# A change to a kernel

A Trainium2 kernel in Tile. Each change is traced through the code before it is run; then its result is given, and at the end why.

## The inputs

From the reference program:

~~~python
D_MODEL = 1024
BATCH = 1
SEQ = 128
DEPTH = 2
DEC_BATCH = 1
DEC_SEQ = 512
PAST_LEN = 128
GRID_W = 64
D_MIX = D_MODEL
M_HEADS = 4
M_DK = 32
M_DV = 64
G_HEADS = 4
G_DK = 32
G_DV = 64
G_RANK = 16
G_TAU = 16.0
A_HEADS = 8
A_DNOPE = 64
A_DROPE = 32
A_DV = 64
A_DQ = 256
A_DC = 128
A_SCALE = (A_DNOPE + A_DROPE) ** -0.5
CHUNK = 64
Q_BLOCK = 128
ROPE_BASE = 10000.0
FFN_HIDDEN = ((8 * D_MODEL + 3 * 256 - 1) // (3 * 256)) * 256
ALPHA = (2 * DEPTH) ** 0.25
BETA = (8 * DEPTH) ** -0.25
IN_SPLITS = (M_HEADS * M_DK, M_HEADS * M_DK, M_HEADS * M_DV, M_HEADS * M_DV, 4 * M_HEADS,
             G_HEADS * G_DK, G_HEADS * G_DK, G_HEADS * G_DV, G_HEADS * G_DV, 2 * G_RANK,
             A_DQ, A_DC, A_DROPE)
IN_COLS = sum(IN_SPLITS)
kernel_name = 'hybrid_mlstm_gla_mla_diffusion_step'
~~~

The reference program's inputs, by name, type and shape:

~~~text
x_prompt: float32 [1, 128, 1024]
x_sample: float32 [1, 512, 1024]
state_mlstm_C: float32 [1, 2, 2, 4, 32, 64]
state_mlstm_n: float32 [1, 2, 2, 4, 32]
state_mlstm_m: float32 [1, 2, 2, 4]
state_gla_S: float32 [1, 2, 2, 4, 32, 64]
cache_mla_ckv: float32 [1, 2, 128, 128]
cache_mla_krope: float32 [1, 2, 128, 32]
c: float32 [1, 1024]
c_ctx: float32 [1024]
w_ada: float32 [2, 1024, 6144]
b_ada: float32 [2, 6144]
w_in: float32 [2, 1024, 2000]
m_gate_b: float32 [2, 16]
m_norm_g: float32 [2, 256]
g_w2: float32 [2, 2, 16, 128]
g_b2: float32 [2, 2, 128]
g_norm_g: float32 [2, 256]
a_q_norm_g: float32 [2, 256]
a_kv_norm_g: float32 [2, 128]
a_w_uq: float32 [2, 256, 768]
a_w_ukv: float32 [2, 128, 1024]
w_out: float32 [2, 1024, 1024]
ln1_g: float32 [2, 1024]
ln1_b: float32 [2, 1024]
w_ffn_gate: float32 [2, 1024, 2816]
w_ffn_up: float32 [2, 1024, 2816]
w_ffn_down: float32 [2, 2816, 1024]
ln2_g: float32 [2, 1024]
ln2_b: float32 [2, 1024]
~~~

## The kernel

This version passes the check below. Parts that the changes do not touch are left out, as marked.

~~~python
import numpy as np
import concourse.bass as bass
import concourse.tile as tile
from concourse import mybir
F32 = mybir.dt.float32
F32R = mybir.dt.float32r
U8 = mybir.dt.uint8
AF = mybir.ActivationFunctionType
ALU = mybir.AluOpType
AX = mybir.AxisListType
PSUM = bass.MemoryType.PSUM
DRAM = bass.MemoryType.DRAM
L = 2
D = 1024
NT = 5
# ... lines 16 to 19 left out
ASC = 96 ** -0.5
CHUNKS = (8, 7, 7)
LEVELS = (64, 32, 16, 8, 4, 2, 1)
NSEG = len(LEVELS) + 2
GN = (256, 384)
GO = (0, 256)
# ... lines 26 to 28 left out
def build(nc, tc, I, O, dbg=None, layers=L, stop=None):
    V, S, P, T = nc.vector, nc.scalar, nc.gpsimd, nc.tensor
    def dma(out, in_):
        return nc.sync.dma_start(out=out, in_=in_)
    def pool(name, bufs=1, **kw):
        return tc.tile_pool(name=name, bufs=bufs, reuse_waits="tile", **kw)
    def act(out, in_, f, **kw):
        return S.activation(out=out, in_=in_, func=f, **kw)
    def tt(out, a, b, op, e=V):
        return e.tensor_tensor(out=out, in0=a, in1=b, op=op)
    def ts(out, a, s1, s2, o0, o1=None, e=V):
        if o1 is None:
            return e.tensor_scalar(out, a, s1, None, op0=o0)
        return e.tensor_scalar(out, a, s1, s2, op0=o0, op1=o1)
    def stt(out, a, s, b, o0, o1, e=V):
        return e.scalar_tensor_tensor(out=out, in0=a, scalar=s, in1=b, op0=o0, op1=o1)
    def mm(out, lhsT, rhs, start=True, stop=True):
        return T.matmul(out, lhsT, rhs, start=start, stop=stop)
    def mm3(out, a, b, start, stop):
        mm(out, a[0], b[0], start, False)
        mm(out, a[0], b[1], False, False)
        mm(out, a[1], b[0], False, stop)
# ... lines 51 to 55 left out
    ADD, SUB, MUL, MAX, MIN = ALU.add, ALU.subtract, ALU.mult, ALU.max, ALU.min
# ... lines 57 to 63 left out
    def psum(name, **tags):
        st = ExitStack()
        p = st.enter_context(tc.tile_pool(name=name, bufs=1, space=PSUM, reuse_waits="tile"))
# ... lines 67 to 71 left out
    def pt(t, name):
        p, n, w = ring[t]
        return p.tile([128, 512] if w == 1 else [128, w, 512], F32, tag=t, bufs=n, name=name)
    def pa(name="pa"):
        return pt("a", name)
    def pb(name="pb"):
        return pt("b", name)
    def pq(name="pq"):
        return pt("q", name)
    RAW, SPL, TAIL = 4, 3, 2
    def raw(name="raw"):
        return wp.tile([128, 1024], F32, tag="raw", bufs=RAW, name=name)
    def wsplit(src, n=1024, own=None):
        r = raw()
        dma(r[:, :n] if len(src.shape) == 2 else
            r[:, :n].rearrange("p (a b) -> p a b", a=src.shape[1]), src)
        p, tag, bufs = own or (wp, "w", SPL)
        h = p.tile([128, 1024], F32R, tag=tag + "h", bufs=bufs, name="wh")
        l = p.tile([128, 1024], F32R, tag=tag + "l", bufs=bufs, name="wl")
        act(h[:, :n], r[:, :n], AF.Copy)
        tt(l[:, :n], r[:, :n], h[:, :n].bitcast(F32), SUB)
        return h, l
    ident = cst.tile([128, 128], F32, name="ident")
    dma(ident, I["c_ident"])
    ones = cst.tile([128, 1], F32, name="ones")
    V.memset(ones, 1.0)
# ... lines 98 to 101 left out
    wseg = cst.tile([128, 2, NSEG * 128], F32R, name="wseg")
    def late_constants():
        dma(maskT, I["c_mask"])
        lvf = raw("lvf")[:, :160].rearrange("p (a b) -> p a b", a=5)
        dma(lvf, I["c_lvm"])
        V.tensor_copy(lvm, lvf)
        dma(dg2, I["c_dg2"])
        for d in range(2):
            V.tensor_copy(expd[:, d].rearrange("p (h x) -> p h x", h=4),
                          ident[0:64, 32 * d:32 * d + 4].unsqueeze(2).to_broadcast([64, 4, 32]))
        for d in range(2):
            for a in range(0, NSEG * 128, 576):
                r = raw()
                dma(r[:, :576], I["c_wseg"][:, d, a:a + 576])
                V.tensor_copy(wseg[:, d, a:a + 576], r[:, :576])
    cT = cst.tile([128, 8, 2], F32, name="cT")
    dma(cT, I["cT"])
    scT = cst.tile([128, 8, 32], F32, name="scT")
    V.memset(scT, 0.0)
    act(scT[:, :, 0:2], cT, AF.Silu)
    tc.keep_in_program_order(load_set(EXP_LN_SET))
    grow = dram.tile([L, 2, 2, 1024], F32, name="grow")
    xsp = dram.tile([NT, 128, 1024], F32, name="xsp")
# ... lines 125 to 152 stand in the diff
            T.transpose(tr[:, b * 128:(b + 1) * 128], rows[:, b * 128:(b + 1) * 128], ident)
        trv = tr.rearrange("p (b j c) -> p b j c", b=4, j=4)
        parts = {0: ((0, 0), (1, 2)), 1: ((2, 2),), 2: ((3, 0),)}[grp]
        for part, j0 in parts:
            V.tensor_copy(mt[:, part].rearrange("p (j b) c -> p b j c", j=2), trv[:, :, j0:j0 + 2, 0:2])
        if grp:
            j0 = 0 if grp == 1 else 2
            for j in range(2):
                dma(grow[l, grp - 1, :, j * 512:(j + 1) * 512], rows[32 * (j0 + j):32 * (j0 + j) + 2, :])
        yield
    lngb = {}
    def affine(l, which, ln):
        mt = modT[l]
        A = cst.tile([128, 8, 2], F32, tag="affA", bufs=2, name="affA")
        B = cst.tile([128, 8, 2], F32, tag="affB", bufs=2, name="affB")
        sh, sc = mt[:, 2 * which], mt[:, 2 * which + 1]
        ts(A, sc, 1.0, None, ADD)
        if ln is None:
            V.tensor_copy(B, sh)
        else:
            g = cst.tile([128, 2, 8], F32, tag="lnfm", bufs=2, name="lnfm")
            dma(g, I["ln_fm"][ln[0], :, 2 * ln[1]:2 * ln[1] + 2, :])
            gg = g[:, 0].unsqueeze(2).to_broadcast([128, 8, 2])
            bb = g[:, 1].unsqueeze(2).to_broadcast([128, 8, 2])
            tt(B, A, bb, MUL)
            tt(B, B, sh, ADD)
            tt(A, A, gg, MUL)
        return A, B
    feat = [(hp.tile([128, 8, GN[g]], F32R, name=f"h{g}"), hp.tile([128, 8, GN[g]], F32R, name=f"l{g}")) for g in range(2)]
    def hT_tiles():
        return feat
    def to_hT(z, t, AB, hT, tmp_pool):
        g, o = tcol(t)
        c = 0 if t == 0 else 1
        A, B = AB
        for hf in range(2):
            tr = pb("hTt")
            for j in range(4):
                k = hf * 4 + j
                T.transpose(tr[:, j * 128:(j + 1) * 128], z[:, k * 128:(k + 1) * 128], ident)
            tmp = tmp_pool.tile([128, 4, 128], F32, tag="hTtmp", bufs=2, name="hTtmp")
            for j in range(4):
                k = hf * 4 + j
                if j % 2:
                    act(tmp[:, j], tr[:, j * 128:(j + 1) * 128], AF.Identity, scale=A[:, k, c:c + 1], bias=B[:, k, c:c + 1])
                else:
                    ts(tmp[:, j], tr[:, j * 128:(j + 1) * 128], A[:, k, c:c + 1], B[:, k, c:c + 1], MUL, ADD)
            h, l = hT[g]
            act(h[:, hf * 4:hf * 4 + 4, o:o + 128], tmp, AF.Copy)
            tt(l[:, hf * 4:hf * 4 + 4, o:o + 128], tmp, h[:, hf * 4:hf * 4 + 4, o:o + 128].bitcast(F32), SUB)
    def rstd_small(out, a, tp, eps, n):
        pr = a.shape[0]
        ae = tp.tile([128, n], F32, tag=f"rs_a{n}", bufs=2, name="rs_a")[:pr]
        y = tp.tile([128, n], F32, tag=f"rs_y{n}", bufs=2, name="rs_y")[:pr]
        t1 = tp.tile([128, n], F32, tag=f"rs_t{n}", bufs=2, name="rs_t")[:pr]
        ts(ae, a, eps, None, ADD)
        act(y, ae, AF.Ln)
        act(y, y, AF.Exp, scale=-0.5)
        tt(t1, y, y, MUL)
        stt(t1, t1, -0.5, ae, MUL, MUL)
        stt(out, t1, 1.5, y, ADD, MUL)
    def hsplit(h, l, src):
        act(h, src, AF.Copy)
        tt(l, src, h.bitcast(F32), SUB)
    def first_units(l):
        return [(I["w_inM"][l], 112), (I["w_inA"][l, 3], 128), (I["w_inA"][l, 4], 128)]
    def mixer(l, hT, adas, pm0, ws=None):
# ... lines 220 to 232 stand in the diff
        gn = pp.tile([128, 512], F32, name="gn")
        dma(gn, I["gn"][l:l + 1, :].to_broadcast([128, 512]))
        b2 = pp.tile([128, 256], F32, name="b2")
        dma(b2, I["g_b2"][l:l + 1, :].to_broadcast([128, 256]))
        gw2 = pp.tile([96, 256], F32, name="gw2")
        dma(gw2[64:96, :], I["g_w2"][l])
        ksc = pp.tile([128, 8], F32, name="ksc")
        def weave(n):
            for _ in range(n):
                next(adas, None)
        def a_tile(src, M, evac, n=1024, wv=0, w=None, gs=(0, 1)):
            weave(wv)
            wh, wl = w or wsplit(src, n)
            wh = wh[:, :n].rearrange("p (k m) -> p k m", k=8)
            wl = wl[:, :n].rearrange("p (k m) -> p k m", k=8)
            for g in gs:
                acc = pa("acc")
                h, lo = hT[g]
                for k in range(8):
                    mm3(acc[:M, :GN[g]], (wh[:, k], wl[:, k]), (h[:, k], lo[:, k]), k == 0, k == 7)
                evac(acc[:M, :GN[g]], slice(GO[g], GO[g] + GN[g]))
        def b_quarter(q, evac, wv=0):
            ws = []
            for u in range(2):
                weave(wv)
                ws.append(wsplit(I["w_inB"][l, q, u]))
            for t in range(NT):
                g, o = tcol(t)
                h, lo = hT[g]
                acc = pa("accB")
                for k in range(8):
                    wh, wl = ws[k // 4]
                    c = slice((k % 4) * 256, (k % 4) * 256 + 256)
                    mm3(acc[:, :256], (h[:, k, o:o + 128], lo[:, k, o:o + 128]), (wh[:, c], wl[:, c]), k == 0, k == 7)
                evac(acc[:, :256], t)
        m1 = ExitStack()
        mp = m1.enter_context(pool(f"ml{l}"))
# ... lines 270 to 272 left out
        P.memset(v1[:, :, :, 64:65], 1.0)
        first = list(zip(first_units(l), ws or [wsplit(src, 8 * M) for src, M in first_units(l)], (misc, qm, km)))
        if l:
            for g in range(2):
                for (src, M), w, dst in first:
                    a_tile(src, M, lambda a, c, dst=dst: act(dst[:, c], a, AF.Copy), n=8 * M, w=w, gs=(g,))
        else:
            todo = [(g, f) for g in range(2) for f in first]
            for part in (todo[:5], todo[5:]):
                accs = [pt("aabbb"[i], "acc") for i in range(len(part))]
# ... lines 283 to 300 left out
        for dst, src, r in ((I_, 96, 0), (F_, 100, 0), (I_, 104, 32), (F_, 108, 32)):
# ... lines 302 to 307 left out
        act(e_, e_, AF.Ln, bias=1.0)
# ... lines 309 to 352 left out
        for i, (src, sc) in enumerate(((I_, -1.0), (e_, KSC), (eg, 1.0))):
            tr = pb("tokT")
# ... lines 355 to 378 left out
        for t in range(NT):
            tr = pb("kT")
# ... lines 381 to 405 left out
        for t in range(NT):
# ... lines 407 to 409 left out
            for d in range(2):
# ... lines 411 to 417 left out
                tt(Dt, Dt, maskT[:, d].unsqueeze(1).to_broadcast([128, 4, 128]), MUL, e=P)
                Dm.append(Dt)
            for p in range(2):
                sq = pq("qk")
                for hh in range(2):
                    h = 2 * p + hh
                    r = slice(32 * h, 32 * h + 32)
                    mm(sq[:, hh, 0:128], km[r, c], qm[r, c])
                for d in range(2):
                    tt(Dm[d][:, 2 * p:2 * p + 2], Dm[d][:, 2 * p:2 * p + 2], sq[:, :, 0:128], MUL)
            for d in range(2):
                o = pb("hnum")
                if t:
                    j = t if d == 0 else 5 - t
                    mm(o[:, :260], qi[:, d, (t - 1) * 128:t * 128], CS[d, j].rearrange("p h v -> p (h v)"), True, False)
                for h in range(4):
                    mm(o[:, h * 65:(h + 1) * 65], Dm[d][:, h], v1[:, t, h], not t, not t or h == 3)
                act(hr[:, d], o[:, :260].rearrange("p (h v) -> p h v", h=4), AF.Copy)
            dn = mp.tile([128, 2, 4, 1], F32, tag="dn", bufs=2, name="dn")
            stt(dn, hr[:, :, :, 64:65], -1.0, hr[:, :, :, 64:65], MUL, MAX)
            tt(dn, dn, tok[:, 2, t].unsqueeze(3), MAX)
            V.reciprocal(dn, dn)
            hs = mp.tile([128, 4, 64], F32, tag="hs", bufs=2, name="hs")
            tt(hr[:, :, :, 0:64], hr[:, :, :, 0:64], dn.to_broadcast([128, 2, 4, 64]), MUL)
            tt(hs, hr[:, 0, :, 0:64], hr[:, 1, :, 0:64], ADD)
            mean = mp.tile([128, 4], F32, tag="mean", bufs=2, name="mean")
            V.tensor_reduce(mean, hs, AX.X, ADD)
            ts(mean, mean, -1.0 / 64, None, MUL)
            hc = mouts[t] = pp.tile([128, 4, 64], F32, tag="hc", bufs=NT, name="hc")
            tt(hc, hs, mean.unsqueeze(2).to_broadcast([128, 4, 64]), ADD)
            act(hs, hc, AF.Square)
            V.tensor_reduce(ssq[:, t, 0], hs, AX.X, ADD)
        m1.close()
        b_quarter(1, lambda acc, t: act(gv[:, t, :], acc, AF.Copy), wv=2)
        def evs(dst, sc=1.0):
            return lambda a, c: act(dst[:, c], a, AF.Copy, scale=sc)
        a_tile(I["w_inA"][l, 5], 128, evs(qg, KSC), wv=2)
        a_tile(I["w_inA"][l, 6], 128, evs(kg), wv=2)
        g1 = ExitStack()
        gp = g1.enter_context(pool(f"gla{l}"))
        At, qh, kh = {}, {}, {}
        Stt, Sc = {}, {}
        for d in range(2):
            Sc[d] = gp.tile([128, 64], F32, name=f"Sc{d}")
            dma(Sc[d], I["sstack"][l, d])
            for j in range(1, 5):
                Stt[d, j] = gp.tile([128, 256], F32, name=f"S{d}{j}")
                if j == 1:
                    dma(Stt[d, j], I["sinit"][l, d])
# ... lines 467 to 489 stand in the diff
                    mm(ep[:, :384], lgh[:, d * 128:(d + 1) * 128], w, True, False)
# ... lines 491 to 499 stand in the diff
            V.tensor_copy(totd[:, t, 0:1], E[0][:, 7, 127:128])
            V.tensor_copy(totd[:, t, 1:2], E[1][:, 7, 0:1])
            tr = pb("khT")
# ... lines 503 to 510 stand in the diff
                k_, q_ = kg[:, c], qg[:, c]
                tt(v(Xk[:, i], 0), v(E[0][:, i], 0), v(k_, 0), MUL, e=P)
# ... lines 513 to 519 stand in the diff
                for hh in range(2):
                    h = 2 * p + hh
                    r = slice(32 * h, 32 * h + 32)
                    mm(lv[0:64, hh, 0:64], Xk[r, 0, 0:64], Xq[r, 0, 64:128])
                    mm(lv[64:128, hh, 0:64], Xk[r, 0, 64:128], Xq[r, 0, 0:64])
                    for b in range(4):
                        o = slice(32 * b, 32 * b + 32)
                        ob = slice(32 * (b ^ 1), 32 * (b ^ 1) + 32)
                        mm(lv[o, hh, 64:96], Xk[r, 1, o], Xq[r, 1, ob])
                        for i in range(2, 7):
                            mm(lv[o, hh, 32 + 32 * i:64 + 32 * i], Xk[r, i, o], Xq[r, i, o])
                        oc = slice(t * 128 + 32 * b, t * 128 + 32 * b + 32)
# ... lines 532 to 538 stand in the diff
                                      lv[:, :, 96 + 32 * i:128 + 32 * i])
                for b in range(4):
                    o = slice(32 * b, 32 * b + 32)
# ... lines 542 to 612 stand in the diff
                U = pb("U2")
                for h in range(4):
                    mm(U[32 * h:32 * h + 32, 0:64], kh[t][:, d, 32 * h:32 * h + 32], gv[:, t, 64 * h:64 * h + 64])
                if j == 0:
                    V.tensor_copy(Sout[:, d], U[:, 0:64])
                else:
                    stt(Sc[d], Sc[d], totd[:, t, d:d + 1], U[:, 0:64], MUL, ADD)
                    for h in range(4):
                        r = slice(32 * h, 32 * h + 32)
# ... lines 622 to 629 stand in the diff
                    j = t if d == 0 else 5 - t
# ... lines 631 to 637 stand in the diff
            V.tensor_reduce(ssq[:, t, 1], sqr, AX.X, ADD)
            rs = gp.tile([128, 8], F32, tag="rs8", bufs=2, name="rs8")
            a8 = gp.tile([128, 8], F32, tag="a8", bufs=2, name="a8")
            ts(a8, ssq[:, t].rearrange("p a b -> p (a b)"), 1.0 / 64, None, MUL)
            rstd_small(rs, a8, gp, 1e-6, 8)
            for i, src in enumerate((mouts[t], go)):
                for h in range(4):
                    stt(src[:, h], src[:, h], rs[:, 4 * i + h:4 * i + h + 1], gate[i, t][:, 64 * h:64 * h + 64], MUL, MUL)
# ... lines 646 to 651 stand in the diff
            for k in range(4):
                T.transpose(tr[:, k * 128:(k + 1) * 128], mixs[k // 2, t][:, (k % 2) * 128:(k % 2) * 128 + 128], ident)
            g, of = tcol(t)
            mh, ml = mixT[g]
            act(mh[:, 0:4, of:of + 128], tr.rearrange("p (k x) -> p k x", k=4), AF.Copy)
            tt(ml[:, 0:4, of:of + 128], tr.rearrange("p (k x) -> p k x", k=4),
               mh[:, 0:4, of:of + 128].bitcast(F32), SUB)
        g1.close()
        persist.close()
        pm.close()
# ... lines 662 to 713 stand in the diff
        def proj(p):
            for hh in range(2):
                Qs[2 * p + hh] = [ap.tile([96, 640], F32R, tag=f"Q{j}", bufs=3, name="Qh") for j in range(2)]
            for hh in range(2):
                h = 2 * p + hh
                for j in range(2):
                    dma(Qs[h][j][64:96, :].bitcast(F32), qr[h // 4][j][32 * (h % 4):32 * (h % 4) + 32, :].bitcast(F32))
            for g in range(2):
                acc, c = q_acc(p, g, pa("qacc"))
                for hh in range(2):
                    q = Qs[2 * p + hh]
                    hsplit(q[0][0:64, c], q[1][0:64, c], acc[64 * hh:64 * hh + 64])
            w = slice(p * 128, (p + 1) * 128)
            for cc in range(2):
                acc = pa("kacc")
                c = slice(cc * 384, (cc + 1) * 384)
                mm3(acc[:, :384], (wkv[0][:, w], wkv[1][:, w]), (ckv[0][:, c], ckv[1][:, c]), True, True)
                for hh in range(2):
                    k = Kt[(2 * p + hh) % 3]
                    hsplit(k[0][0:64, c], k[1][0:64, c], acc[64 * hh:64 * hh + 64, :384])
        def scores(h):
            q, k = Qs[h], Kt[h % 3]
            for t in range(1, NT):
                sp = pq("sp")
                for cc in range(2):
# ... lines 739 to 748 stand in the diff
            sp = pb("spp")
            for hh in range(2):
                h = 2 * p + hh
                q, k = Qs[h], Kt[h % 3]
# ... lines 753 to 764 stand in the diff
                T.transpose(tr[:, (t - 1) * 128:t * 128], Ps[h, t][:, kt * 128:(kt + 1) * 128], ident)
            PT = ap.tile([128, 512], F32, tag="PT", bufs=6, name="PT")
            if kt % 2:
                V.tensor_copy(PT, tr)
            else:
                act(PT, tr, AF.Copy)
# ... lines 771 to 800 stand in the diff
            show(f"att{p}", on)
            for g in range(2):
                mh, ml = mixT[g]
                hsplit(mh[:, 4 + p], ml[:, 4 + p], on[:, GO[g]:GO[g] + GN[g]])
        proj(0)
        scores(0)
        for p in range(4):
            scores(2 * p + 1)
            prompt_scores(p)
            PA = [ptile(2 * p, kt) for kt in range(NT)]
            if p < 3:
                proj(p + 1)
                scores(2 * p + 2)
# ... lines 814 to 819 stand in the diff
    def b_form(units, lhs, nk, evac, own=None):
        tl = [pa("accd") for _ in range(NT)]
        tail = len(units) - TAIL - (2 if own else 0)
        held = []
        for ui, (src, ks) in enumerate(units):
            wh, wl = wsplit(src, 512 * len(ks), own if own and tail <= ui < tail + 2 else None)
            if ui >= tail:
                held.append((wh, wl, ks))
                continue
            for i, k in enumerate(ks):
                c = slice(512 * i, 512 * i + 512)
                for t in range(NT):
                    mm3(tl[t], lhs(k, t), (wh[:, c], wl[:, c]), k == 0, False)
        for t in range(NT):
            for wh, wl, ks in held:
                for i, k in enumerate(ks):
                    c = slice(512 * i, 512 * i + 512)
                    mm3(tl[t], lhs(k, t), (wh[:, c], wl[:, c]), k == 0, k == nk - 1)
            evac(tl[t], t)
    def norm_rows(fp, x, t, st):
        mv = fp.tile([128, 2], F32, tag="mv", bufs=2, name="mv")
        V.bn_aggr(mv, st)
        rs = fp.tile([128, 1], F32, tag="lrs", bufs=2, name="lrs")
        rstd_small(rs, mv[:, 1:2], fp, 1e-5, 1)
        nb = fp.tile([128, 1], F32, tag="lnb", bufs=2, name="lnb")
        stt(nb, mv[:, 0:1], -1.0, rs, MUL, MUL)
        act(x, x, AF.Identity, scale=rs, bias=nb)
    def tail_half(l, mixT, xsrc, adas):
        fs = psum(f"ps_f{l}", a=(6, 1), b=(2, 1)) if l or layers == 1 else psum(f"ps_f{l}", a=(5, 1), b=(2, 1), c=(1, 1))
        fp = fs.enter_context(pool(f"ffn{l}"))
        arp[0] = fp
# ... lines 851 to 853 left out
        def bcast_rows(n):
            gt = fp.tile([128, 2, 1024], F32, tag="grow", bufs=1, name="grow")
            for c in range(2):
                dma(gt[:, c], grow[l, n, c:c + 1].to_broadcast([128, 1024]))
            lw = fp.tile([128, 2, 1024], F32, tag="lrow", bufs=1, name="lrow")
            for c in range(2):
                dma(lw[:, c], I["ln_rows"][l, 2 * n + c:2 * n + c + 1].to_broadcast([128, 1024]))
            return gt, lw
        def evac_to_x(gt, hf, first, stats):
            def f(acc, t):
                c = slice(hf * 512, hf * 512 + 512)
                tmp = fp.tile([128, 512], F32, tag="etmp", bufs=2, name="etmp")
                tt(tmp, acc, gt[:, 0 if t == 0 else 1, c], MUL)
                if first:
                    stt(x[t][:, c], x[t][:, c], ALPHA, tmp, MUL, ADD)
                else:
                    tt(x[t][:, c], x[t][:, c], tmp, ADD)
                if stats is not None:
                    V.bn_stats(stats[t][:, hf], x[t][:, c])
# ... lines 873 to 886 left out
        AB = affine(l, 1, (l, 0))
        hh = hT_tiles()
# ... lines 889 to 896 left out
        for hf in range(2):
# ... lines 898 to 907 left out
        for ci, nm_ in enumerate(CHUNKS):
# ... lines 909 to 949 left out
            if last:
                tc.keep_in_program_order(load_set(EXP_LN_SET))
                if l + 1 < layers:
                    AB = affine(l + 1, 0, (l, 1))
# ... lines 954 to 982 left out
    for t in range(NT):
        r = p0.tile([128, 1024], F32, tag="xrow", bufs=NT, name="xrow")
        dma(r, xin(t))
        for hf in range(2):
            tr = pb("hTt")
# ... lines 988 to 994 left out
    for hf in range(2):
        acc = pq("ada")
        bias = p0.tile([64, 512], F32, tag="adab", bufs=2, name="adab")
# ... lines 998 to 1005 left out
        rows = p0.tile([64, 512], F32, tag="adar", bufs=2, name="adar")
# ... lines 1007 to 1045 left out
def _consts():
# ... lines 1047 to 1072 left out
    c["c_rope"] = np.stack([np.tile(cos, (4, 1)), np.tile(sin, (4, 1))], 1)
    return c
def layout(x):
# ... lines 1076 to 1082 left out
    sp = np.cumsum((128, 128, 256, 256, 16, 128, 128, 256, 256, 32, 256, 128, 32))[:-1]
    mq, mk, mv, mo, mg, gq, gk, gv, gg, ga, acq, ackv, akr = np.split(w, sp, axis=2)
# ... lines 1085 to 1107 left out
    nope, rope = uq[..., :64].reshape(L, 2, 128, 512), uq[..., 64:]
# ... lines 1109 to 1141 left out
    I = {k: nc.dram_tensor(k, v.shape, mybir.dt.from_np(v.dtype), kind="ExternalInput").ap() for k, v in arrays.items()}
# ... lines 1143 to 1156 left out
~~~

## The check

Each version is built for the chip and then run in the instruction-level simulator with its race detector on. The run must end, and the outputs must be finite and agree with the reference within bounds. A version can fail by a data race, a semaphore race, a deadlock, NaN or inf, wrong values, a read of memory that it has not written, or a refusal by the build. The simulator fills memory that was never written with NaN and refuses most reads of bytes that still belong to an earlier tile. Tile gives a tile its slot at its first write; tiles of one tag take their slots in the order in which the code first writes them, while other ready work may be reordered; a deadlock over slots is found when the kernel is built.

## Change 1, to the kernel above

~~~diff
--- before.py
+++ after.py
@@ -125,28 +125,24 @@
     modT = {}
     arp = {}
     def araw(name):
-        return arp[0].tile([128, 1024], F32, tag="araw", bufs=2, name=name)
+        return arp[0].tile([128, 512], F32, tag="araw", bufs=3, name=name)
     def ada(l, grp):
         if l not in modT:
             modT[l] = cst.tile([128, 4, 8, 2], F32, name=f"modT{l}")
         mt = modT[l]
         acc = pt("c", "ada")
         for k in range(8):
-            rs = []
-            for hf in range(2):
-                r = araw("araw") if grp or l or (2 * k + hf) % 3 == 2 else raw()
-                dma(r, I["w_ada"][l, k * 128:(k + 1) * 128, grp * 2048 + hf * 1024: grp * 2048 + (hf + 1) * 1024])
-                rs.append(r)
             for j in range(4):
-                mm(acc[32 * j:32 * j + 32, :], scT[:, k, :], rs[j // 2][:, (j % 2) * 512:(j % 2) * 512 + 512],
-                   k == 0, k == 7)
+                r = araw("araw")
+                dma(r, I["w_ada"][l, k * 128:(k + 1) * 128, grp * 2048 + j * 512: grp * 2048 + (j + 1) * 512])
+                mm(acc[32 * j:32 * j + 32, :], scT[:, k, :], r, k == 0, k == 7)
             if k < 7:
                 yield
-        bias = araw("adab")[:, :512]
+        bias = araw("adab")
         for j in range(4):
             dma(bias[32 * j:32 * j + 32, :],
                 I["b_ada"][l:l + 1, grp * 2048 + j * 512: grp * 2048 + (j + 1) * 512].to_broadcast([32, 512]))
-        rows = araw("adar")[:, :512]
+        rows = araw("adar")
         tt(rows, acc, bias, ADD)
         tr = pt("c", "adaT")
         for b in range(4):
@@ -220,13 +216,14 @@
         pm = pm0 if l == 0 else psum(f"ps_m{l}", q=(1, 2), a=(2, 1), b=(4, 1))
         lat = ExitStack()
         pr = lat.enter_context(pool(f"lat{l}", side="right"))
-        akv = pr.tile([128, 640], F32, name="akv")
         misc = pr.tile([112, 640], F32, name="misc")
         cq = (pr.tile([128, 2, 640], F32R, name="cqh"), pr.tile([128, 2, 640], F32R, name="cql"))
         ckv = (pr.tile([128, 768], F32R, name="ckvh"), pr.tile([128, 768], F32R, name="ckvl"))
         persist = ExitStack()
         pp = persist.enter_context(pool(f"persist{l}"))
         arp[0] = pp
+        acq = [pp.tile([128, 640], F32, name=f"acq{i}") for i in range(2)]
+        akv = pp.tile([128, 640], F32, name="akv")
         qg = pp.tile([128, 640], F32, name="qg")
         kg = pp.tile([128, 640], F32, name="kg")
         gv = pp.tile([128, NT, 256], F32, name="gv")
@@ -467,23 +464,44 @@
                 else:
                     P.memset(Stt[d, j], 0.0)
         totd = gp.tile([128, NT, 2], F32, name="totd")
+        gate, mixs = {}, {}
+        for t in range(NT):
+            for q in range(2):
+                gate[q, t] = gp.tile([128, 256], F32, name=f"gate{q}{t}")
+        def evg(q):
+            def f(acc, t):
+                e = gate[q, t]
+                act(e, acc, AF.Exp, scale=-1.0)
+                act(e, e, AF.Ln, bias=1.0)
+                act(e, e, AF.Exp, scale=-1.0)
+                if q:
+                    tt(e, acc, e, MUL)
+                tt(e, e, gn[:, q * 256:(q + 1) * 256], MUL, e=P)
+            return f
+        Sout = gp.tile([128, 2, 64], F32, name="Sout")
+        for t in range(NT):
+            qh[t] = gp.tile([128, 2, 128], F32, name=f"qh{t}")
+            kh[t] = gp.tile([128, 2, 128], F32, name=f"kh{t}")
+            At[t] = gp.tile([128, 4, 128], F32, name=f"At{t}")
+        g2 = ExitStack()
+        gi = g2.enter_context(pool(f"glat{l}"))
         for t in (0, 1, 4, 2, 3):
             c = slice(t * 128, (t + 1) * 128)
             z = pb("z")
             mm(z[:, :256], misc[64:96, c], gw2[64:96, :])
-            zb = gp.tile([128, 256], F32, tag="zb", bufs=2, name="zb")
-            ze = gp.tile([128, 256], F32, tag="ze", bufs=1, name="ze")
+            zb = gi.tile([128, 256], F32, tag="zb", bufs=2, name="zb")
+            ze = gi.tile([128, 256], F32, tag="ze", bufs=1, name="ze")
             tt(zb, z[:, :256], b2, ADD)
             stt(ze, zb, -1.0, zb, MUL, MIN)
             act(ze, ze, AF.Exp)
             act(ze, ze, AF.Ln, bias=1.0)
             stt(zb, zb, 0.0, ze, MIN, SUB)
-            lgh = gp.tile([128, 256], F32R, tag="lgh", bufs=1, name="lgh")
-            lgl = gp.tile([128, 256], F32R, tag="lgl", bufs=1, name="lgl")
+            lgh = gi.tile([128, 256], F32R, tag="lgh", bufs=1, name="lgh")
+            lgl = gi.tile([128, 256], F32R, tag="lgl", bufs=1, name="lgl")
             hsplit(lgh, lgl, zb)
             E = []
             for d in range(2):
-                Ed = gp.tile([128, NSEG, 128], F32, tag="E", bufs=3, name=f"E{d}")
+                Ed = gi.tile([128, NSEG, 128], F32, tag="E", bufs=3, name=f"E{d}")
                 for s3 in range(3):
                     ep = pb("ep")
                     w = wseg[:, d, s3 * 384:(s3 + 1) * 384]
@@ -491,9 +509,7 @@
                     mm(ep[:, :384], lgl[:, d * 128:(d + 1) * 128], w, False, True)
                     act(Ed[:, 3 * s3:3 * s3 + 3], ep[:, :384].rearrange("p (a b) -> p a b", a=3), AF.Exp, scale=1.0 / 16)
                 E.append(Ed)
-            qh[t] = gp.tile([128, 2, 128], F32, tag="qh", bufs=NT, name="qh")
-            kh[t] = gp.tile([128, 2, 128], F32, tag="kh", bufs=NT, name="kh")
-            kx = gp.tile([128, 2, 128], F32, tag="kx", bufs=1, name="kx")
+            kx = gi.tile([128, 2, 128], F32, tag="kx", bufs=1, name="kx")
             for d in range(2):
                 tt(kx[:, d], kg[:, c], E[d][:, 8], MUL)
                 tt(qh[t][:, d], qg[:, c], E[d][:, 7], MUL)
@@ -503,8 +519,8 @@
             for d in range(2):
                 T.transpose(tr[:, d * 128:(d + 1) * 128], kx[:, d], ident)
             act(kh[t], tr[:, :256].rearrange("p (d x) -> p d x", d=2), AF.Copy)
-            Xk = gp.tile([128, 7, 128], F32, tag="Xk", bufs=1, name="Xk")
-            Xq = gp.tile([128, 7, 128], F32, tag="Xq", bufs=1, name="Xq")
+            Xk = gi.tile([128, 7, 128], F32, tag="Xk", bufs=1, name="Xk")
+            Xq = gi.tile([128, 7, 128], F32, tag="Xq", bufs=1, name="Xq")
             for i, hw in enumerate(LEVELS):
                 def v(a, half):
                     return a.rearrange("p (n s h) -> p n s h", s=2, h=hw)[:, :, half]
@@ -513,7 +529,7 @@
                 tt(v(Xk[:, i], 1), v(E[1][:, i], 1), v(k_, 1), MUL, e=P)
                 tt(v(Xq[:, i], 1), v(E[0][:, i], 1), v(q_, 1), MUL)
                 tt(v(Xq[:, i], 0), v(E[1][:, i], 0), v(q_, 0), MUL)
-            A = At[t] = gp.tile([128, 4, 128], F32, tag="At", bufs=NT, name="At")
+            A = At[t]
             for p in range(2):
                 lv = pq("lv")
                 hs2 = slice(2 * p, 2 * p + 2)
@@ -532,7 +548,7 @@
                         mm(lv[o, hh, 256:288], kg[r, oc], qg[r, oc])
                 act(A[0:64, hs2, 64:128], lv[0:64, :, 0:64], AF.Copy)
                 act(A[64:128, hs2, 0:64], lv[64:128, :, 0:64], AF.Copy)
-                ac = gp.tile([128, 2, 32], F32, tag="ac", bufs=2, name="ac")
+                ac = gi.tile([128, 2, 32], F32, tag="ac", bufs=2, name="ac")
                 tt(ac, lv[:, :, 256:288], dg2.unsqueeze(1).to_broadcast([128, 2, 32]), MUL)
                 for i in range(5):
                     V.copy_predicated(ac, lvm[:, i].unsqueeze(1).to_broadcast([128, 2, 32]),
@@ -542,71 +558,101 @@
                     ob = slice(32 * (b ^ 1), 32 * (b ^ 1) + 32)
                     act(A[o, hs2, ob], lv[o, :, 64:96], AF.Copy)
                     P.tensor_copy(A[o, hs2, o], ac[o])
-        gate, mixs = {}, {}
-        def evg(q):
-            def f(acc, t):
-                e = gate[q, t] = gp.tile([128, 256], F32, tag="gate", bufs=10, name="gate")
-                act(e, acc, AF.Exp, scale=-1.0)
-                act(e, e, AF.Ln, bias=1.0)
-                act(e, e, AF.Exp, scale=-1.0)
-                if q:
-                    tt(e, acc, e, MUL)
-                tt(e, e, gn[:, q * 256:(q + 1) * 256], MUL, e=P)
-            return f
         b_quarter(2, evg(0), wv=2)
         b_quarter(3, evg(1), wv=2)
-        agn = pr.tile([128, 3], F32, name="agn")
+        agn = pp.tile([128, 3], F32, name="agn")
         dma(agn, I["agn"][l])
-        sq = [pr.tile([128, 640], F32, tag="sq2", bufs=2, name="sq2") for _ in range(2)]
-        def evq(i):
+        ts(agn[:, 0:2], agn[:, 0:2], ASC, None, MUL)
+        srcs = (acq[0], acq[1], akv)
+        def evlat(i):
             def f(a, c):
-                act(cq[0][:, i, c], a, AF.Copy, scale=agn[:, i:i + 1])
-                stt(cq[1][:, i, c], a, agn[:, i:i + 1], cq[0][:, i, c].bitcast(F32), MUL, SUB)
-                act(sq[i][:, c], a, AF.Square)
+                act(srcs[i][:, c], a, AF.Copy)
             return f
-        def evkv(a, c):
-            act(akv[:, c], a, AF.Copy)
-        a_tile(I["w_inA"][l, 2], 128, evkv, wv=2)
-        a_tile(I["w_inA"][l, 0], 128, evq(0), wv=2)
-        a_tile(I["w_inA"][l, 1], 128, evq(1), wv=2)
+        for i in range(3):
+            a_tile(I["w_inA"][l, i], 128, evlat(i), wv=2)
         ssp = pa("ssp")
-        def ssum(i, a):
+        for i in range(3):
+            sq = pp.tile([128, 640], F32, tag="sq2", bufs=1, name="sq2")
+            act(sq, srcs[i], AF.Square)
             for t in range(NT):
-                mm(ssp[:, 5 * i + t:5 * i + t + 1], a[:, t * 128:(t + 1) * 128], ones[:, 0:1])
-        ssum(0, sq[0])
-        ssum(1, sq[1])
-        sqk = pr.tile([128, 640], F32, tag="sq2", bufs=2, name="sq2")
-        act(sqk, akv, AF.Square)
-        ssum(2, sqk)
-        ra_ = pr.tile([128, 10], F32, name="ra_")
+                mm(ssp[:, 5 * i + t:5 * i + t + 1], sq[:, t * 128:(t + 1) * 128], ones[:, 0:1])
+        ra_ = pp.tile([128, 10], F32, name="ra_")
         V.tensor_copy(ra_[:, 0:5], ssp[:, 0:5])
         tt(ra_[:, 0:5], ra_[:, 0:5], ssp[:, 5:10], ADD)
         ts(ra_[:, 0:5], ra_[:, 0:5], 1.0 / 256, None, MUL)
         ts(ra_[:, 5:10], ssp[:, 10:15], 1.0 / 128, None, MUL)
-        rr = pr.tile([128, 10], F32, name="rr")
-        rstd_small(rr, ra_, pr, 1e-6, 10)
-        rq = pr.tile([128, 2, NT], F32, name="rq")
-        ts(rq[:, 0], rr[:, 0:5], ASC, None, MUL)
-        ts(rq[:, 1], rr[:, 0:5], -ASC, None, MUL)
-        for t0, n in ((0, 4), (4, 1)):
-            R_ = pa("Rb")
-            for i in range(n):
-                T.transpose(R_[:, i * 128:(i + 1) * 128],
-                            rr[:, 5 + t0 + i:6 + t0 + i].to_broadcast([128, 128]), ident)
-            c = slice(t0 * 128, (t0 + n) * 128)
-            stt(akv[:, c], akv[:, c], agn[:, 2:3], R_[:, :n * 128], MUL, MUL)
-        nc_ = pr.tile([128, 128], F32, name="nc_")
+        rr = pp.tile([128, 10], F32, name="rr")
+        rstd_small(rr, ra_, pp, 1e-6, 10)
+        for j in range(2):
+            for t0, n in ((0, 4), (4, 1)):
+                R_ = pa("Rb")
+                for i in range(n):
+                    T.transpose(R_[:, i * 128:(i + 1) * 128],
+                                rr[:, 5 * j + t0 + i:5 * j + 1 + t0 + i].to_broadcast([128, 128]), ident)
+                c = slice(t0 * 128, (t0 + n) * 128)
+                for i in ((0, 1), (2,))[j]:
+                    stt(srcs[i][:, c], srcs[i][:, c], agn[:, i:i + 1], R_[:, :n * 128], MUL, MUL)
+        for i in range(2):
+            hsplit(cq[0][:, i], cq[1][:, i], acq[i])
+        nc_ = pp.tile([128, 128], F32, name="nc_")
         dma(nc_, I["ckvT"][l])
         for dst, src in ((slice(0, 128), akv[:, 0:128]), (slice(128, 256), nc_), (slice(256, 768), akv[:, 128:640])):
             hsplit(ckv[0][:, dst], ckv[1][:, dst], src)
         tr = pa("ckT")
         T.transpose(tr[:, 0:128], akv[:, 0:128], ident)
         T.transpose(tr[:, 128:160], misc[0:32, 0:128], ident[0:32, 0:32])
-        cko = pr.tile([128, 160], F32, name="cko")
+        cko = pp.tile([128, 160], F32, name="cko")
         V.tensor_copy(cko, tr[:, 0:160])
         dma(O["ckv"][l], cko[:, 0:128])
         dma(O["kr"][l], cko[:, 128:160])
-        Sout = gp.tile([128, 2, 64], F32, name="Sout")
+        g2.close()
+        lat2 = ExitStack()
+        qp = lat2.enter_context(pool(f"qr{l}", side="right"))
+        qr = [[qp.tile([128, 640], F32R, name=f"qr{r}{i}") for i in range(2)] for r in range(2)]
+        Vt = qp.tile([128, 6, 512], F32, name="Vt")
+        krs = [qp.tile([32, 768], F32R, name=f"krs{j}") for j in range(2)]
+        kc = qp.tile([32, 128], F32, name="kc")
+        dma(kc, I["krT"][l])
+        cs = [pp.tile([128, 640], F32, tag="sq2", bufs=1, name="cs")[:, 0:512], akv[:, 0:512]]
+        for i in range(2):
+            dma(cs[i], I["c_rope"][:, i])
+        kr, krt = misc[0:32, 128:640], misc[32:64, 128:640]
+        tt(kr, kr, cs[0][0:32], MUL)
+        tt(krt, krt, cs[1][32:64], MUL)
+        tt(kr, kr, krt, ADD)
+        for c, src in ((slice(0, 128), misc[0:32, 0:128]), (slice(128, 256), kc), (slice(256, 768), kr)):
+            hsplit(krs[0][:, c], krs[1][:, c], src)
+        wuq = [wsplit(I["w_uq"][l, k]) for k in range(2)]
+        def q_acc(m, g, acc):
+            c = slice(GO[g], GO[g] + GN[g])
+            w = slice(m * 128, (m + 1) * 128)
+            for k in range(2):
+                mm3(acc[:, :GN[g]], (wuq[k][0][:, w], wuq[k][1][:, w]), (cq[0][:, k, c], cq[1][:, k, c]), k == 0, k == 1)
+            return acc[:, :GN[g]], c
+        wkv = wsplit(I["w_ukv"][l])
+        def rope_part(r, m, dst):
+            for g in range(2):
+                ac_, c = q_acc(m, g, pa("racc"))
+                act(dst[:, c], ac_, AF.Copy)
+        def rope(r):
+            a, b = acq
+            rope_part(r, 4 + r, a)
+            yield
+            rope_part(r, 6 + r, b)
+            tt(a[:, 128:640], a[:, 128:640], cs[0], MUL)
+            tt(b[:, 128:640], b[:, 128:640], cs[1], MUL)
+            tt(a[:, 128:640], a[:, 128:640], b[:, 128:640], ADD)
+            hsplit(qr[r][0], qr[r][1], a)
+            yield
+        def vals():
+            for kt in range(6):
+                acc = pa("vacc")
+                c = slice(kt * 128, (kt + 1) * 128)
+                mm3(acc, (ckv[0][:, c], ckv[1][:, c]), (wkv[0][:, 512:1024], wkv[1][:, 512:1024]), True, True)
+                act(Vt[:, kt], acc, AF.Copy)
+                yield
+        from itertools import chain
+        prep = chain(rope(0), vals(), rope(1))
         for j in range(0, 4):
             for d in range(2):
                 t = pos2tile(d, j)
@@ -622,8 +668,9 @@
                         P.tensor_copy(Stt[d, j + 1][r, 64 * h:64 * h + 64], Sc[d][r])
                 if j == 0:
                     dma(O["S"][l, d].rearrange("h d v -> (h d) v"), Sout[:, d])
-        gos = {}
         for t in range(NT):
+            next(prep, None)
+            next(prep, None)
             o = pb("go")
             if t:
                 for d in range(2):
@@ -631,7 +678,7 @@
                     mm(o[:, :256], qh[t][:, d], Stt[d, j], d == 0, False)
             for h in range(4):
                 mm(o[:, 64 * h:64 * h + 64], At[t][:, h], gv[:, t, 64 * h:64 * h + 64], not t, not t or h == 3)
-            go = gos[t] = gp.tile([128, 4, 64], F32, tag="go", bufs=NT, name="go")
+            go = qh[t].rearrange("p d (a v) -> p (d a) v", a=2)
             V.tensor_copy(go, o[:, :256].rearrange("p (h v) -> p h v", h=4))
             sqr = gp.tile([128, 4, 64], F32, tag="sqr", bufs=1, name="sqr")
             act(sqr, go, AF.Square)
@@ -646,6 +693,8 @@
                 show(f"mix{i}{t}", src)
                 mixs[i, t] = src.rearrange("p h v -> p (h v)")
         weave(100)
+        for _ in prep:
+            pass
         mixT = hT_tiles()
         for t in range(NT):
             tr = pb("mxT")
@@ -662,52 +711,11 @@
         pm = psum(f"ps_a{l}", q=(2, 2), a=(1, 1), b=(2, 1), o=(1, 1))
         at = ExitStack()
         ap = at.enter_context(pool(f"att{l}"))
-        qr = [[ap.tile([128, 640], F32R, name=f"qr{r}{i}") for i in range(2)] for r in range(2)]
-        Vt = ap.tile([128, 6, 512], F32, name="Vt")
         sums = ap.tile([128, NT, 8], F32, name="sums")
         Kt = [[ap.tile([96, 768], F32R, name=f"K{i}{j}") for j in range(2)] for i in range(3)]
-        rp_ = ExitStack()
-        rp = rp_.enter_context(pool(f"rope{l}"))
-        kr = rp.tile([32, 768], F32, name="kr")
-        krs = [rp.tile([32, 768], F32R, name=f"krs{j}") for j in range(2)]
-        cs = rp.tile([128, 2, 512], F32, name="cs")
-        dma(cs, I["c_rope"])
-        krt = pr.tile([128, 640], F32, tag="sq2", bufs=2, name="krt")[0:32, 0:512]
-        V.tensor_copy(kr[:, 0:128], misc[0:32, 0:128])
-        dma(kr[:, 128:256], I["krT"][l])
-        tt(kr[:, 256:768], misc[0:32, 128:640], cs[0:32, 0], MUL)
-        tt(krt, misc[32:64, 128:640], cs[32:64, 1], MUL)
-        tt(kr[:, 256:768], kr[:, 256:768], krt, ADD)
-        hsplit(krs[0], krs[1], kr)
         for i in range(3):
             for j in range(2):
                 dma(Kt[i][j][64:96, :].bitcast(F32), krs[j].bitcast(F32))
-        wuq = [wsplit(I["w_uq"][l, k]) for k in range(2)]
-        def q_acc(m, g, acc):
-            c = slice(GO[g], GO[g] + GN[g])
-            w = slice(m * 128, (m + 1) * 128)
-            for k in range(2):
-                mm3(acc[:, :GN[g]], (wuq[k][0][:, w], wuq[k][1][:, w]), (cq[0][:, k, c], cq[1][:, k, c]), k == 0, k == 1)
-            return acc[:, :GN[g]], c
-        for r in range(2):
-            a = rp.tile([128, 640], F32, tag="ra", bufs=2, name="qra")
-            b = rp.tile([128, 640], F32, tag="rb", bufs=2, name="qrb")
-            for m, dst in ((4 + r, a), (6 + r, b)):
-                acc = pq("racc")
-                for g in range(2):
-                    ac_, c = q_acc(m, g, acc[:, g])
-                    act(dst[:, c], ac_, AF.Copy)
-            tt(a[:, 128:640], a[:, 128:640], cs[:, 0], MUL)
-            tt(b[:, 128:640], b[:, 128:640], cs[:, 1], MUL)
-            tt(a[:, 128:640], a[:, 128:640], b[:, 128:640], ADD)
-            hsplit(qr[r][0], qr[r][1], a)
-        wkv = wsplit(I["w_ukv"][l])
-        for kt in range(6):
-            acc = pt("bao"[kt % 3], "vacc")
-            c = slice(kt * 128, (kt + 1) * 128)
-            mm3(acc, (ckv[0][:, c], ckv[1][:, c]), (wkv[0][:, 512:1024], wkv[1][:, 512:1024]), True, True)
-            act(Vt[:, kt], acc, AF.Copy)
-        rp_.close()
         am = ExitStack()
         ap = am.enter_context(pool(f"am{l}"))
         Qs, Ps, Pp = {}, {}, {}
@@ -739,10 +747,9 @@
                     tc_, kc = slice(t * 128, (t + 1) * 128), slice(128 + cc * 320, 448 + cc * 320)
                     mm3(sp[:, cc, 0:320], (q[0][:, tc_], q[1][:, tc_]), (k[0][:, kc], k[1][:, kc]), True, True)
                 nm = ap.tile([128, 1], F32, tag="nm", bufs=4, name="nm")
-                V.tensor_reduce(nm, sp[:, :, 0:320], AX.XY, MAX)
-                tt(nm, nm, rq[:, 1, t:t + 1], MUL)
+                V.tensor_reduce(nm, sp[:, :, 0:320], AX.XY, MAX, negate=True)
                 Pt = ap.tile([128, 640], F32, tag="Pt", bufs=10, name="Pt")
-                act(Pt.rearrange("p (a b) -> p a b", a=2), sp[:, :, 0:320], AF.Exp, bias=nm, scale=rq[:, 0, t:t + 1],
+                act(Pt.rearrange("p (a b) -> p a b", a=2), sp[:, :, 0:320], AF.Exp, bias=nm,
                     accum_out=sums[:, t, h:h + 1])
                 Ps[h, t] = Pt
         def prompt_scores(p):
@@ -753,12 +760,11 @@
                 mm3(sp[:, hh * 128:(hh + 1) * 128], (q[0][:, 0:128], q[1][:, 0:128]), (k[0][:, 0:128], k[1][:, 0:128]),
                     True, True)
             nm = ap.tile([128, 2], F32, tag="nm2", bufs=2, name="nm2")
-            V.tensor_reduce(nm, sp[:, 0:256].rearrange("p (a b) -> p a b", a=2), AX.X, MAX)
-            ts(nm, nm, rq[:, 1, 0:1], None, MUL)
+            V.tensor_reduce(nm, sp[:, 0:256].rearrange("p (a b) -> p a b", a=2), AX.X, MAX, negate=True)
             Pp[p] = ap.tile([128, 256], F32, tag="Pp", bufs=1, name="Pp")
             for hh in range(2):
                 act(Pp[p][:, hh * 128:(hh + 1) * 128], sp[:, hh * 128:(hh + 1) * 128], AF.Exp, bias=nm[:, hh:hh + 1],
-                    scale=rq[:, 0, 0:1], accum_out=sums[:, 0, 2 * p + hh:2 * p + hh + 1])
+                    accum_out=sums[:, 0, 2 * p + hh:2 * p + hh + 1])
         def ptile(h, kt):
             tr = pb("PT")
             for t in range(1, NT):
@@ -771,30 +777,41 @@
             return PT
         def values(p, PA):
             O_ = pt("o", "O")
-            for kt in range(NT):
-                PB = ptile(2 * p + 1, kt)
-                for hh in range(2):
-                    h = 2 * p + hh
-                    mm(O_[64 * hh:64 * hh + 64, :], Vt[:, 1 + kt, h * 64:(h + 1) * 64], (PA[kt], PB)[hh], kt == 0, kt == NT - 1)
-            tr = pb("PTp")
-            for hh in range(2):
-                T.transpose(tr[:, hh * 128:(hh + 1) * 128], Pp[p][:, hh * 128:(hh + 1) * 128], ident)
-            PTp = ap.tile([128, 256], F32, tag="PTp", bufs=1, name="PTp")
-            V.tensor_copy(PTp, tr[:, 0:256])
-            Op = pb("Op")
-            for hh in range(2):
-                h = 2 * p + hh
-                mm(Op[64 * hh:64 * hh + 64, 0:128], Vt[:, 0, h * 64:(h + 1) * 64], PTp[:, hh * 128:(hh + 1) * 128])
             rec = ap.tile([128, NT, 2], F32, tag="rec", bufs=2, name="rec")
             V.reciprocal(rec, sums[:, :, 2 * p:2 * p + 2])
             Rs = ap.tile([128, 640], F32, tag="Rs", bufs=1, name="Rs")
-            for t0, n in ((0, 4), (4, 1)):
+            PTp = ap.tile([128, 256], F32, tag="PTp", bufs=1, name="PTp")
+            def prompt_T():
+                tr = pb("PTp")
+                for hh in range(2):
+                    T.transpose(tr[:, hh * 128:(hh + 1) * 128], Pp[p][:, hh * 128:(hh + 1) * 128], ident)
+                V.tensor_copy(PTp, tr[:, 0:256])
+            def prompt_O():
+                Op = pa("Op")
+                for hh in range(2):
+                    h = 2 * p + hh
+                    mm(Op[64 * hh:64 * hh + 64, 0:128], Vt[:, 0, h * 64:(h + 1) * 64], PTp[:, hh * 128:(hh + 1) * 128])
+                return Op
+            def recips(t0, n):
                 Rr = pb("Rr")
                 for i in range(n):
                     for hh in range(2):
                         mm(Rr[64 * hh:64 * hh + 64, i * 128:(i + 1) * 128],
                            rec[:, t0 + i, hh:hh + 1].to_broadcast([128, 64]), ident)
                 act(Rs[:, t0 * 128:(t0 + n) * 128], Rr[:, :n * 128], AF.Copy)
+            for kt in range(NT):
+                PB = ptile(2 * p + 1, kt)
+                for hh in range(2):
+                    h = 2 * p + hh
+                    mm(O_[64 * hh:64 * hh + 64, :], Vt[:, 1 + kt, h * 64:(h + 1) * 64], (PA[kt], PB)[hh], kt == 0, kt == NT - 1)
+                if kt == 0:
+                    prompt_T()
+                elif kt == 1:
+                    recips(0, 4)
+                elif kt == 2:
+                    Op = prompt_O()
+                elif kt == 3:
+                    recips(4, 1)
             on = ap.tile([128, 640], F32, tag="on", bufs=1, name="on")
             tt(on[:, 0:128], Op[:, 0:128], Rs[:, 0:128], MUL)
             tt(on[:, 128:640], O_, Rs[:, 128:640], MUL)
@@ -814,6 +831,7 @@
             values(p, PA)
         am.close()
         at.close()
+        lat2.close()
         lat.close()
         pm.close()
         return mixT
~~~

### Trace

1. The diff by hunk.
 - `araw` becomes [128, 512] with bufs=3, and `ada` loads and multiplies one 512-column piece at a time.
 - `akv` moves from `pr` to `pp`, and two `acq` tiles [128, 640] join it.
 - `gate`, `qh`, `kh` and `At` become named `gp` tiles, and `Sout` is placed earlier. The temporaries `zb` to `ac` move to a new pool `gi`.
 - The latent block stores raw projections in `acq` and `akv`, then normalises them in place. `agn[:, 0:2]` absorbs `ASC`.
 - After `g2.close()` a right-side pool `qp` holds `qr`, `Vt`, `krs` and `kc`. The key rope runs in place in `misc`, and query rope and values become the generator `prep`.
 - `prep` is advanced twice per `t`. `go` becomes a view of `qh[t]`.
 - The rope pool leaves attention. Score scales disappear, and `negate=True` replaces the multiply by `rq`.
 - `values` interleaves four helper calls, and `Op` moves to PSUM tag `a`.

2. `ada`. For k=0, j=0..3 each `r` is loaded by `dma(r, ...)` and read by one `mm` into rows 32j of `acc`. With three slots, the fourth piece takes the slot of the first once its matmul is done. The flags remain k==0 and k==7 per 32-row quadrant, and the output quadrants are separate. At the end `bias` and `rows` occupy two of three slots, and each is written before `tt(rows, acc, bias, ADD)` and the transposes read it. Each shape is now 512 wide, so the old slice is not missed. `arp[0]` is needed at k=0; the printed assignment `arp[0] = pp` precedes every `weave` in the mixer. Any earlier advance stands in left-out lines.

3. Pool nesting. Left side: `pp`, `gp`, `gi`; `g2.close()` precedes `g1.close()` and `persist.close()`. Right side: `pr`, then `qp`; `lat2.close()` precedes `lat.close()`. No `gi` tile is named after `g2.close()`: the later loop uses `kh`, `qh`, `At`, `totd`, `Sc`, `Stt`, all from `gp`. `krs` is read by the `Kt` loads after `persist.close()`, but `krs` lies in `qp`, still open.

4. Space, as changes only. `gi` holds 2048 + 1024 + 1024 + 1024 + 13824 + 1024 + 7168 + 512 = 27648 bytes. `qp` holds 10240 + 12288 + 6144 + 512 = 29184, so the exchange costs 1536. The removed `go` ring gives back 5120 and `araw` 2048. `acq`, `akv` and `sq2` cost 10240 in `pp`, against 7680 removed from `pr`. The net during the linear-attention phase is a decrease. In attention `krs` and `kc` stay 6656 bytes longer, and `pr` is at least 7680 smaller. Space does not suggest a refusal.

5. Is the latent normalisation the same arithmetic? `ssp` columns 5i+t sum squares of `acq[0]`, `acq[1]`, `akv`. `ra_[:, 0:5]` combines the first two over 256, and `ra_[:, 5:10]` takes the third over 128. For j=0 the transposes use `rr` columns 0..3, then 4; for j=1 columns 5..8, then 9. `stt(srcs[i][:, c], ..., agn[:, i:i+1], R_)` multiplies each token column by its own rstd. Query rows therefore carry rstd times `ASC`, exactly what `rq[:, 0]` used to supply at the exponential. The bias `nm` is now the negated maximum of already scaled scores, so the softmax agrees. `sq2` with one slot is written by `act`, read by five matmuls, and then reused; no iteration holds two.

6. Buffers reused for rope. `cs[0]` takes the `sq2` slot after the last sum. `cs[1] = akv[:, 0:512]` is overwritten by DMA after the two `ckv` splits from `akv` and the `ckT` transpose have read `akv` in code order; Tile orders the write behind those reads. `acq` is overwritten by `rope_part` only after `hsplit(cq[0][:, i], cq[1][:, i], acq[i])`. `rope(1)` overwrites the same tiles after `hsplit(qr[0][0], qr[0][1], a)`. These orders hold.

7. The in-place key rope needs partitions checked. `kr, krt = misc[0:32, 128:640], misc[32:64, 128:640]`.
 - `tt(kr, kr, cs[0][0:32], MUL)`: inputs start at 0 and 0.
 - `tt(krt, krt, cs[1][32:64], MUL)`: inputs start at 32 and 32, output at 32.
 - `tt(kr, kr, krt, ADD)`: in0 starts at partition 0, in1 at partition 32, both in SBUF, on `nc.vector` by the default `e=V`.
 
 The removed code wrote its product to a separate `krt` at `[0:32, 0:512]`, so both inputs of its addition started at 0. The new code leaves the product in partitions 32 to 63. Does any line move it before the addition? None; the three calls are consecutive. The Trainium skill's page "VectorE: DVE Perf Modes" states that the compiler back end compares the start partitions of SBUF inputs of `tensor_tensor` and refuses the instruction with NCC_IBIR297 when they differ. Neither operand is in PSUM, so no exemption applies. Tile's waits around such an instruction guard against a hang; they do not make the operands legal for the back end.

8. Are there other mixed-quadrant inputs? `hsplit` into `krs` uses `misc[0:32]`, `kc` and `krs`, all at 0. `hsplit(q[0][0:64, c], ..., acc[64 * hh:...])` has one input in PSUM. Only the rope addition offends.

9. `prep` and the go loop. Ten `next` calls meet two yields of `rope(0)`, six of `vals` and two of `rope(1)`; the final drain finishes the chain. It uses `pa`, while `go` uses `pb`, and each accumulator is evacuated before the next yield. `wuq` and `wkv` occupy three weight slots, equal to `SPL`, with no later `wsplit` in the mixer.

10. `go = qh[t].rearrange(...)` is [128, 4, 64]; its write follows the matmuls that read `qh[t]`, and `V.tensor_copy(go, o...)` depends on their result. In `values`, `Op` is taken at kt==2 and consumed after kt==4; no other `pa` is requested between. `PTp` is written at kt==0 before `prompt_O`, and `Rs` is complete after kt==3 before `on` reads it.

11. Weighing. Slots, order, arithmetic and space close. The single fault is `tt(kr, kr, krt, ADD)` with SBUF inputs at partitions 0 and 32, present on every schedule and met at build, before any simulated value. The uncertainty is whether the build applies that back-end rule, since Tile has its own handling for the hang. The forecast is a refusal by the build.

Verdict before the run: the build refuses it (chance of passing: 27 in 100).

### Result

The version passed the check.

## Why change 1 passed

A near version was refused by the build:

~~~text
ValueError: Not enough space for pool "qr0" with 28.5 kb per partition, max_allocated=0 in MemoryType.SB. There was 27.375 kb per partition left
  Pool allocated at kernel.py:610
  line 1171, in kernel: program(nc, arrays)
  line 1165, in program: build(nc, tc, I, O, **kw)
  line 1050, in build: top.close()
~~~

From that version to this one:

~~~diff
--- before.py
+++ after.py
@@ -669,5 +669,4 @@
                 if j == 0:
                     dma(O["S"][l, d].rearrange("h d v -> (h d) v"), Sout[:, d])
-        gos = {}
         for t in range(NT):
             next(prep, None)
@@ -680,5 +679,5 @@
             for h in range(4):
                 mm(o[:, 64 * h:64 * h + 64], At[t][:, h], gv[:, t, 64 * h:64 * h + 64], not t, not t or h == 3)
-            go = gos[t] = gp.tile([128, 4, 64], F32, tag="go", bufs=NT, name="go")
+            go = qh[t].rearrange("p d (a v) -> p (d a) v", a=2)
             V.tensor_copy(go, o[:, :256].rearrange("p (h v) -> p h v", h=4))
             sqr = gp.tile([128, 4, 64], F32, tag="sqr", bufs=1, name="sqr")
~~~

The pool that the message refuses is the right-side pool `qr0`, opened after `g2.close()` while `gp` and `pp` are still open. It holds `qr` 10240, `Vt` 12288, `krs` 6144 and `kc` 512 bytes, 29184 in all, which is the message's 28.5 kb. The deciding rule comes from the message: a pool's whole size must fit in what the open pools leave.

The line that keeps it right is `go = qh[t].rearrange("p d (a v) -> p (d a) v", a=2)`. The near version kept `go` as a `gp` ring of NT=5 tiles [128, 4, 64] F32, 5 × 1024 = 5120 bytes. It had 27.375 kb left, 1.125 kb too little. With the ring gone, 32.375 kb would be left, so 3.875 kb spare (arithmetic from the message, not printed by a run).

The view is also safe as data. `qh[t]` is [128, 2, 128], the same 256 floats as [128, 4, 64]. Its last readers are the matmuls `mm(o[:, :256], qh[t][:, d], Stt[d, j], ...)`, and `V.tensor_copy(go, o...)` needs their result. For t=0 no printed line of that loop reads the old values of `qh[0]`. The old values are not needed afterwards, and `mixs` then holds the gated output. The removed `gos` has no other printed reader.

On a chip. No chip run of this version is shown, and a pass in the simulator leaves that open.

The trace in hindsight. Step 7 went wrong. It saw correctly that `tt(kr, kr, krt, ADD)` has SBUF inputs starting at partitions 0 and 32, and that "VectorE: DVE Perf Modes" says the compiler back end refuses this with NCC_IBIR297. It then assumed, unchecked, that the check's build applies that rule. The check as printed builds and runs in the simulator, and Tile is described as making the later Vector instructions that can hang with such an instruction wait for it. That treats the instruction as accepted. The result does not settle the skill page's rule: the check's build passed the instruction, and nothing shown says whether the compiler back end's check was part of it. Step 11 named this doubt and still ranked the refusal first.

Step 4's figures recount correctly: +1536 − 5120 − 2048 + 10240 − 7680 = −3072. It closed without saying that the `go` view decides the sign; without it the same sum is +2048. Step 10 closed the view's ordering correctly.

To carry over. When temporaries are traded for a large pool beside pools still open, redo the space sum without each saving to find which reuse carries the fit, then check that the reused tile's last reader comes first. The refusal NCC_IBIR297 that the skill page ascribes to the compiler back end, for a `tensor_tensor` whose SBUF inputs start at different partitions, does not by itself forecast a refusal in this check's build.
